# A change to a kernel

A Trainium2 kernel in Tile. Each change is traced through the code before it is run; then its result is given, and at the end why.

## The inputs

From the reference program:

~~~python
D_MODEL = 1024
BATCH = 1
SEQ = 2048
DEPTH = 1
MIX_WIDTH = D_MODEL
MLSTM_HEADS = 4
MLSTM_WIDTH = MIX_WIDTH // 2
MLSTM_V_DIM = MLSTM_WIDTH // MLSTM_HEADS
MLSTM_QK_DIM = MLSTM_V_DIM // 2
QK_WIDTH = MLSTM_HEADS * MLSTM_QK_DIM
QK_CONV = 4
CHUNK = 64
POOL_WIDTH = MIX_WIDTH - MLSTM_WIDTH
POOL_WINDOWS = (2, 4, 8, 16)
POOL_GROUPS = len(POOL_WINDOWS)
POOL_GROUP_DIM = POOL_WIDTH // POOL_GROUPS
D_FF = 2816
FFN_CONV = 3
EPS = 1e-6
SPLITS = (2 * QK_WIDTH,
          2 * QK_WIDTH + MLSTM_WIDTH,
          2 * QK_WIDTH + 2 * MLSTM_WIDTH,
          2 * QK_WIDTH + 2 * MLSTM_WIDTH + 2 * MLSTM_HEADS)
IN_WIDTH = SPLITS[-1] + POOL_WIDTH
kernel_name = "hymba_mlstm_multiscale_pool_convffn"
_drawn_inputs = setup_inputs
def setup_inputs(seed: int = 0) -> dict:
    key = jax.random.key(seed)
    ks = jax.random.split(key, 16)
    f32 = jnp.float32
    nrm = lambda k, shape, s: (jax.random.normal(k, shape, f32) * s).astype(f32)
    f_bias = jnp.broadcast_to(jnp.linspace(3.0, 6.0, MLSTM_HEADS, dtype=f32), (DEPTH, MLSTM_HEADS))
    b_gates = jnp.concatenate([nrm(ks[3], (DEPTH, MLSTM_HEADS), 0.1),
                               f_bias + nrm(ks[4], (DEPTH, MLSTM_HEADS), 0.1)], axis=-1)
    return {
        "x": nrm(ks[0], (BATCH, SEQ, D_MODEL), 1.0),
        "mix_norm": 1.0 + nrm(ks[1], (DEPTH, D_MODEL), 0.02),
        "w_in": nrm(ks[2], (DEPTH, D_MODEL, IN_WIDTH), D_MODEL ** -0.5),
        "b_gates": b_gates,
        "w_qk_conv": nrm(ks[5], (DEPTH, QK_CONV, 2 * QK_WIDTH), QK_CONV ** -0.5),
        "head_norm": 1.0 + nrm(ks[6], (DEPTH, MLSTM_WIDTH), 0.02),
        "w_pool": nrm(ks[7], (DEPTH, POOL_GROUPS, POOL_GROUP_DIM, POOL_GROUP_DIM), POOL_GROUP_DIM ** -0.5),
        "pool_scale": 1.0 + nrm(ks[8], (DEPTH, POOL_WIDTH), 0.02),
        "w_out": nrm(ks[9], (DEPTH, MIX_WIDTH, D_MODEL), MIX_WIDTH ** -0.5),
        "ffn_norm": 1.0 + nrm(ks[10], (DEPTH, D_MODEL), 0.02),
        "w_up": nrm(ks[11], (DEPTH, D_MODEL, 2 * D_FF), D_MODEL ** -0.5),
        "w_ffn_conv": nrm(ks[12], (DEPTH, FFN_CONV, 2 * D_FF), FFN_CONV ** -0.5),
        "b_ffn_conv": nrm(ks[13], (DEPTH, 2 * D_FF), 0.02),
        "w_down": nrm(ks[14], (DEPTH, D_FF, D_MODEL), D_FF ** -0.5),
        "final_norm": 1.0 + nrm(ks[15], (D_MODEL,), 0.02),
    }
def setup_inputs(seed=0):
    import zlib
    import numpy as np
    out = dict(_drawn_inputs(seed))
    spreads = {}
    factors = {'mix_norm': 3.136,
     'head_norm': 8.0,
     'pool_scale': 5.467,
     'ffn_norm': 4.608,
     'b_ffn_conv': 4.582,
     'final_norm': 2.864}
    for name, (base, spread) in spreads.items():
        noise = np.random.default_rng([zlib.crc32(name.encode()), seed]).standard_normal(out[name].shape)
        drawn = base * np.exp(spread * noise) if base else spread * noise
        out[name] = __import__('jax').numpy.asarray(drawn.astype(out[name].dtype))
    for name, factor in factors.items():
        out[name] = (out[name] * factor).astype(out[name].dtype)
    return out
~~~

## The kernel

This version passes the check below. Parts that the changes do not touch are left out, as marked.

~~~python
from contextlib import ExitStack
import concourse.bass as bass
import concourse.tile as tile
from concourse import mybir
F32 = mybir.dt.float32
F32R = mybir.dt.float32r
BF16 = mybir.dt.bfloat16
AF = mybir.ActivationFunctionType
ALU = mybir.AluOpType
AX = mybir.AxisListType
P = 128
SEQ = 2048
D = 1024
KT = D // P
BT = 512
NB = SEQ // BT
TT = BT // P
H = 4
DK = 64
DV = 128
VA = DV + 2
DFF = 2816
NJ = DFF // P
HT = 1024
HTT = HT // P
WINDOWS = (2, 4, 8, 16)
HALO = 16
EPS = 1e-6
V_MIX = 0
V_FFN = V_MIX + KT
V_HEAD = V_FFN + KT
V_PSC = V_HEAD + 4
V_QKC = V_PSC + 4
V_FC = V_QKC + 16
V_FB = V_FC + 2 * NJ * 3
V_BG = V_FB + 2 * NJ
V_N = V_BG + TT * 8
C_ID = 0
C_TRI = C_ID + P
C_TAB = C_TRI + P
# ... lines 41 to 46 stand in the diff
    def add(self, steps, every=1):
        s = [steps, every, 0]
        self.streams.append(s)
        return s
    def tick(self):
        for s in list(self.streams):
            s[2] += 1
            if s[2] >= s[1]:
                s[2] = 0
                if next(s[0], self) is self:
                    self.streams.remove(s)
    def finish(self, *which):
        while any(s in self.streams for s in which or list(self.streams)):
            for s in which or list(self.streams):
                if s in self.streams and next(s[0], self) is self:
                    self.streams.remove(s)
def trunk(tc, x, xT, w_in, w_gate, w_pool, w_out, w_up, w_down, vecs, fin, cst, out):
    nc = tc.nc
    pe, act, dve, pool, sp = nc.tensor, nc.scalar, nc.vector, nc.gpsimd, nc.sync
    def f(ap):
        return ap.bitcast(F32)
    def split_h(h, src, scale=None):
        if scale is None:
            act.copy(out=h, in_=src)
        else:
            act.activation(h, src, AF.Copy, scale=scale)
    def split_l(h, l, src, scale=None):
        if scale is None:
            dve.tensor_tensor(out=l, in0=src, in1=f(h), op=ALU.subtract)
        else:
            dve.scalar_tensor_tensor(out=l, in0=src, scalar=scale, in1=f(h), op0=ALU.mult, op1=ALU.subtract)
    def split(h, l, src, scale=None):
        split_h(h, src, scale)
        split_l(h, l, src, scale)
    def products(o, terms, first=True, last=True):
        n = len(terms)
        for i, ((lh, ll), (rh, rl)) in enumerate(terms):
            pe.matmul(o, lhsT=lh, rhs=rh, start=first and i == 0, stop=False)
            pe.matmul(o, lhsT=lh, rhs=rl, start=False, stop=False)
            pe.matmul(o, lhsT=ll, rhs=rh, start=False, stop=last and i == n - 1)
    def parts(t, *idx):
        return t[(slice(None), 0) + idx], t[(slice(None), 1) + idx]
    sides = Sides()
    tick = sides.tick
    with ExitStack() as ctx:
        con = ctx.enter_context(tc.tile_pool(name="con", bufs=1, side="left"))
        psum = ctx.enter_context(tc.tile_pool(name="ps", bufs=2, space=bass.MemoryType.PSUM))
        dram = ctx.enter_context(tc.tile_pool(name="scr", bufs=1, space=bass.MemoryType.DRAM))
        sml = ctx.enter_context(tc.tile_pool(name="sml", bufs=2, side="left"))
        ctx.enter_context(tc.manual_schedule())
        def big():
            return psum.tile([P, 512], F32, tag="big", name="big", bufs=4)
        def bank(shape):
# ... lines 100 to 110 stand in the diff
            dve.tensor_tensor(out=t, in0=y, in1=y, op=ALU.mult)
            dve.tensor_tensor(out=t, in0=t, in1=v, op=ALU.mult)
            dve.tensor_scalar(t, t, -0.5, 1.5, op0=ALU.mult, op1=ALU.add)
            dve.tensor_tensor(out=y, in0=y, in1=t, op=ALU.mult)
            return y
        vec = con.tile([P, V_N], F32, name="vec")
        ident = con.tile([P, P], F32, name="ident")
        ones = con.tile([P, 1], F32, name="ones")
# ... lines 119 to 124 stand in the diff
        units = []
        for b in range(NB):
            units += [w_in[g, kp] for g in range(4) for kp in range(KT // 2)]
            if b:
                units += [w_out[h, kp] for h in range(2) for kp in range(KT // 2)]
        units += [w_out[h, kp] for h in range(2) for kp in range(KT // 2)]
        raws, whl = {}, {}
        def w_load(n):
            if n < len(units):
                raws[n] = mix.tile([P, 2, 512], F32, tag="wraw", name="wraw", bufs=2)
                sp.dma_start(raws[n], units[n])
# ... lines 136 to 143 left out
        def project(op, evacuate, before=None):
            banks = [None] * 4
            for half in range(2):
                n = used[0]
                used[0] += 2
                step = 0
                for i in range(4):
                    if half == 0:
                        banks[i] = big()
                    for m in range(2):
                        kp = 2 * half + m
                        products(banks[i], [op(whl[n + m], kp, j, i) for j in range(2)], first=kp == 0, last=kp == KT // 2 - 1)
                        if step in (0, 3):
                            w_split_h(n + 2 + step // 3)
                        elif step in (1, 4):
                            w_split_l(n + 2 + step // 3)
                            w_load(n + 4 + step // 3)
                        if half == 1 and m == 1:
                            evacuate(i, banks[i])
                        elif before is not None and half == 1 and m == 0:
                            before(i)
                        tick()
                        step += 1
                del whl[n], whl[n + 1]
        flags = set()
# ... lines 169 to 262 stand in the diff
            pool.memset(C, 0.0)
            pool.memset(f(c_now), 0.0)
            pool.memset(m_now[:, TT:TT + 1], 0.0)
            for t in range(TT):
                pool.memset(f(va[t][:, :, :, DV:]), 0.0)
            yield
# ... lines 269 to 283 stand in the diff
                    return (c[0][:, sl], c[1][:, sl]), a
                return (a[0][:, sl], a[1][:, sl]), c
# ... lines 286 to 297 stand in the diff
            qk = state["qk", b]
            for i in range(4):
# ... lines 300 to 367 stand in the diff
            yield
            dve.scalar_tensor_tensor(out=lf, in0=gt[:, :, 4:8], scalar=0.0, in1=e, op0=ALU.min, op1=ALU.subtract)
# ... lines 370 to 493 stand in the diff
                    for p in range(2):
# ... lines 495 to 504 stand in the diff
                    act.activation(junk, nums[h % 2][:, h // 2, 0:DV], AF.Square, scale=rd[:, h:h + 1], accum_out=ssq[:, h:h + 1])
                yield
                r = yield from rsqrt(ssq, H, 1.0 / DV)
                dve.tensor_tensor(out=rd, in0=rd, in1=r, op=ALU.mult)
# ... lines 509 to 514 stand in the diff
            yield from until("u", b)
            for g, win in enumerate(WINDOWS):
# ... lines 517 to 552 stand in the diff
            def op(w, kp, j, i):
                a = parts(mixT[2 * kp + j])
                sl = slice(i * P, (i + 1) * P)
                return (a[0][:, sl], a[1][:, sl]), parts(w, j)
            for hf in range(2):
                cs = slice(hf * 512, (hf + 1) * 512)
# ... lines 559 to 563 left out
                def before(t):
                    if t == 0:
                        if at is not None:
                            at(hf)
                        load(0)
                        load(1)
                def evacuate(t, o):
                    g = b * TT + t
                    dve.tensor_tensor(out=xr[t], in0=o, in1=xr[t], op=ALU.add)
                    junk = mix.tile([P, 512], BF16, tag="xjunk", name="xjunk")
                    act.activation(junk, xr[t], AF.Square, accum_out=ssq2[:, g, hf:hf + 1])
# ... lines 575 to 582 stand in the diff
                late = [sides.add(pooling(b)), sides.add(heads_out(b))]
            elif b < NB - 1:
                out_proj(b - 1)
                late = [sides.add(pooling(b)), sides.add(heads_out(b))]
            else:
                def at(hf):
                    if hf:
                        sides.add(heads_out(b))
                out_proj(b - 1, at)
                sides.finish()
# ... lines 593 to 598 stand in the diff
        def norm2(hh):
# ... lines 600 to 606 stand in the diff
                    xs[t] = ff1.tile([P, D], F32, tag="xn", name="xn", bufs=3)
                    sp.dma_start(xs[t], x2d[t0 + t])
            def scale(t):
                if t < HTT:
                    pool.tensor_scalar(xs[t], xs[t], r[:, t:t + 1], 1.0, op0=ALU.mult, op1=ALU.mult)
            for t in range(3):
# ... lines 613 to 617 left out
            for t in range(0, HTT, 2):
                yield from until("h2", hh, t // TT)
                sl = slice((t % TT) * P, (t % TT + 2) * P)
# ... lines 621 to 670 left out
        ff2 = tc.alloc_tile_pool(name="ff2", bufs=1, side="left", reuse_waits="tile")
# ... lines 672 to 685 left out
        def acc_load(hh, t):
            acc[hh, t] = ff2.tile([P, D], F32, tag=f"acc{t}", name=f"acc{t}")
# ... lines 688 to 705 left out
        def up(hh, j):
# ... lines 707 to 709 left out
            pre = [ff2.tile([P, 2 + HT], F32, tag="praw", name="praw", bufs=2) for _ in range(2)]
# ... lines 711 to 736 left out
        def down(hh, js):
            n0 = hh * NJ
            ws = [dw.pop(n0 + j) for j in js]
            ha = [acts.pop((hh, j)) for j in js]
            for t in range(HTT):
                sl = slice(t * P, (t + 1) * P)
# ... lines 743 to 749 stand in the diff
                if js[-1] == NJ - 1:
                    sides.add(final(hh, t))
        def final(hh, t):
            a = acc[hh, t]
# ... lines 754 to 760 stand in the diff
            if hh == 0:
                acc_load(1, t)
        def prepare(hh, js):
            for j in js:
                yield from down_split(hh * NJ + j)
                down_load(hh * NJ + j + 2)
# ... lines 767 to 773 left out
        for hh in range(2):
# ... lines 775 to 790 left out
def kernel(**inputs):
# ... lines 792 to 802 left out
    vecs = np.concatenate([
# ... lines 804 to 809 left out
    cst = np.zeros((P, C_N), np.float32)
    cst[:, C_ID:C_ID + P] = np.eye(P)
    cst[:, C_TRI:C_TRI + P] = np.triu(np.ones((P, P)))
    for g, win in enumerate(WINDOWS):
# ... lines 814 to 835 left out
~~~

## The check

Each version is built for the chip and then run in the instruction-level simulator with its race detector on. The run must end, and the outputs must be finite and agree with the reference within bounds. A version can fail by a data race, a semaphore race, a deadlock, NaN or inf, wrong values, a read of memory that it has not written, or a refusal by the build. The simulator fills memory that was never written with NaN and refuses most reads of bytes that still belong to an earlier tile. Tile gives a tile its slot at its first write; tiles of one tag take their slots in the order in which the code first writes them, while other ready work may be reordered; a deadlock over slots is found when the kernel is built.

## Change 1, to the kernel above

~~~diff
--- before.py
+++ after.py
@@ -41,6 +41,7 @@
 C_N = C_TAB + 4 * HALO
 GW = 32
 NTMP = 6
+NEG = -3.0e38
 class Sides:
     def __init__(self):
         self.streams = []
@@ -100,11 +101,18 @@
             return psum.tile(shape, F32, tag="mm", name="mm", bufs=2)
         def nbank(shape):
             return psum.tile(shape, F32, tag="num", name="num", bufs=2)
-        def rsqrt(ssq, n, scale):
+        def exp_ln_tables():
+            act.preload_act_table_set("natural_log_exp_and_others")
+        def wait(n):
+            for _ in range(n):
+                yield
+        def rsqrt(ssq, n, scale, tables=False):
             v = sml.tile([P, n], F32, tag=f"rv{n}", name="rv")
             t = sml.tile([P, n], F32, tag=f"rt{n}", name="rt")
             y = sml.tile([P, n], F32, tag=f"ry{n}", name="ry")
             dve.tensor_scalar(v, ssq, scale, EPS, op0=ALU.mult, op1=ALU.add)
+            if tables:
+                exp_ln_tables()
             act.activation(t, v, AF.Ln)
             act.activation(y, t, AF.Exp, scale=-0.5)
             yield
@@ -119,6 +127,7 @@
         ssq2 = con.tile([P, SEQ // P, 2], F32, name="ssq2")
         x2d = [dram.tile([P, D], F32, name=f"x2d{t}") for t in range(SEQ // P)]
         mix = tc.alloc_tile_pool(name="mix", bufs=1, side="left", reuse_waits="tile")
+        sm1 = tc.alloc_tile_pool(name="sm1", bufs=2, side="right", reuse_waits="tile")
         ph1 = tc.alloc_tile_pool(name="ph1", bufs=1, side="right", reuse_waits="tile")
         hT = [ph1.tile([P, 2, BT], F32R, name=f"hT{k}") for k in range(KT)]
         mixT = [mix.tile([P, 2, BT], F32R, name=f"mixT{k}") for k in range(KT)]
@@ -169,94 +178,117 @@
         def until(*flag):
             while flag not in flags:
                 yield
-        norm_r = {}
+        free = {"mm": 2, "num": 2, "prs": 2, "tmp": NTMP}
+        def take(ring, n=1):
+            while free[ring] < n:
+                yield
+            free[ring] -= n
+        def take_now(ring, n=1):
+            while free[ring] < n:
+                tick()
+            free[ring] -= n
+        def give(ring, n=1):
+            free[ring] += n
+        def tmp():
+            return ph1.tile([P, HALO + BT], F32, tag="tmp", name="tmp", bufs=NTMP)
+        norm_r, norm_R = {}, {}
         def norm_scale(b):
-            sq = sml.tile([P, TT, 2], F32, tag="nsq", name="nsq")
+            sq = sm1.tile([P, TT, 2], F32, tag="nsq", name="nsq")
             for t in range(TT):
                 for i in range(2):
-                    xt = ph1.tile([P, HALO + BT], F32, tag="tmp", name="tmp", bufs=NTMP)
+                    yield from take("tmp")
+                    xt = tmp()
                     sp.dma_start(xt[:, 0:512], x[(b * TT + t) * P:(b * TT + t + 1) * P, i * 512:(i + 1) * 512])
-                    yield
+                    if b or i:
+                        yield from wait(2 if b else 1)
                     junk = ph1.tile([P, 512], BF16, tag="junk", name="junk")
                     act.activation(junk, xt[:, 0:512], AF.Square, accum_out=sq[:, t, i:i + 1])
-            ssq = sml.tile([P, TT], F32, tag="nssq", name="nssq")
+                    give("tmp")
+            ssq = sm1.tile([P, TT], F32, tag="nssq", name="nssq")
             dve.tensor_tensor(out=ssq, in0=sq[:, :, 0], in1=sq[:, :, 1], op=ALU.add)
             r = yield from rsqrt(ssq, TT, 1.0 / D)
-            rs = sml.tile([P, 2, TT], F32, tag="rs", name="rs")
-            rh = sml.tile([P, TT], F32R, tag="rh", name="rh")
+            norm_r[b] = sm1.tile([P, TT], F32, tag="nr", name="nr")
+            rs = sm1.tile([P, 2, TT], F32, tag="rs", name="rs")
+            rh = sm1.tile([P, TT], F32R, tag="rh", name="rh")
+            dve.tensor_copy(norm_r[b], r)
             dve.tensor_copy(rh, r)
             dve.tensor_copy(rs[:, 0], f(rh))
             dve.tensor_tensor(out=rs[:, 1], in0=r, in1=f(rh), op=ALU.subtract)
+            yield
+            yield from take("prs")
             dg = ph1.tile([P, 2, TT, P], F32R, tag="prs", name="prs", bufs=2)
             for i in range(2):
                 dve.tensor_tensor(out=dg[:, i], in0=ident.unsqueeze(1).to_broadcast([P, TT, P]), in1=rs[:, i].unsqueeze(2).to_broadcast([P, TT, P]), op=ALU.mult)
-            yield
+            yield from wait(3)
+            yield from take("mm")
             rp = bank([P, BT])
             for i in range(2):
                 pe.matmul(rp, lhsT=ones_r, rhs=dg[:, i].rearrange("p t c -> p (t c)"), start=i == 0, stop=i == 1)
-            R = ph1.tile([P, BT], F32, tag="R", name="R")
-            act.copy(out=R, in_=rp)
-            norm_r[b] = R
-            yield
+            give("prs")
+            yield
+            norm_R[b] = ph1.tile([P, BT], F32, tag="R", name="R")
+            act.copy(out=norm_R[b], in_=rp)
+            give("mm")
         xts = {}
-        def norm_load(b, k):
+        def x_load(b, k):
             if b < NB and k < KT:
-                xts[b, k] = ph1.tile([P, BT], F32, tag="xT", name="xT", bufs=3)
+                xts[b, k] = ph1.tile([P, BT], F32, tag="xT", name="xT", bufs=2)
                 sp.dma_start(xts[b, k], xT[b, k])
-        def norm_apply(b, ks):
+        def x_split(b, ks):
             for k in ks:
-                z = ph1.tile([P, HALO + BT], F32, tag="tmp", name="tmp", bufs=NTMP)
-                zv = z[:, 0:BT]
-                dve.scalar_tensor_tensor(out=zv, in0=xts.pop((b, k)), scalar=vec[:, V_MIX + k:V_MIX + k + 1], in1=norm_r[b], op0=ALU.mult, op1=ALU.mult)
-                norm_load(b, k + 3)
-                split_h(hT[k][:, 0], zv)
-                yield
-                split_l(hT[k][:, 0], hT[k][:, 1], zv)
-                yield
-        x_first = norm_scale(0)
+                g = vec[:, V_MIX + k:V_MIX + k + 1]
+                xk = xts.pop((b, k))
+                split_h(hT[k][:, 0], xk, g)
+                yield
+                split_l(hT[k][:, 0], hT[k][:, 1], xk, g)
+                flags.add(("x", b, k))
+                x_load(b, k + 2)
+                yield
+        sp.dma_start(vec, vecs)
+        x_load(0, 0)
+        w_load(0)
+        x_load(0, 1)
+        w_load(1)
+        exp_ln_tables()
         sp.dma_start(ident, cst[:, C_ID:C_ID + P])
-        sp.dma_start(vec, vecs)
+        dve.memset(ones, 1.0)
         ones_r = ph1.tile([P, P], F32R, name="ones_r")
-        dve.memset(ones, 1.0)
         dve.tensor_copy(ones_r, ones.to_broadcast([P, P]))
-        for _ in range(6):
-            next(x_first)
-        w_load(0)
-        w_load(1)
-        for k in range(3):
-            norm_load(0, k)
-        for _ in x_first:
-            pass
+        first = x_split(0, range(KT))
+        next(first)
         w_split_h(0)
+        next(first)
         w_split_l(0)
         w_load(2)
-        for _ in norm_apply(0, range(4)):
-            pass
+        next(first)
+        next(first)
         w_split_h(1)
         w_split_l(1)
         w_load(3)
+        for _ in range(4):
+            next(first)
+        sides.add(first)
         tri = ph1.tile([P, P], F32R, name="tri")
-        id4 = ph1.tile([H, H], F32R, name="id4")
-        selp = ph1.tile([H, 2, P], F32R, name="selp")
+        id16 = ph1.tile([16, 16], F32R, name="id16")
+        selp = ph1.tile([16, TT * 2, P], F32R, name="selp")
         tab = ph1.tile([P, 4, HALO], F32, name="tab")
-        zero = ph1.tile([H, P], F32, name="zero")
-        cr = ph1.tile([P, C_N - C_TRI], F32, tag="tmp", name="cr", bufs=NTMP)
-        wgr = ph1.tile([P, KT, GW], F32, tag="tmp", name="wgr", bufs=NTMP)
+        cr = tmp()
+        wgr = tmp()[:, 0:KT * 8].rearrange("p (k c) -> p k c", k=KT)
         wg = ph1.tile([P, KT, GW], F32R, name="wg")
-        wpr = ph1.tile([P, 512], F32, tag="tmp", name="wpr", bufs=NTMP)
+        wpr = tmp()[:, 0:512]
+        free["tmp"] -= 3
         wp = ph1.tile([P, 2, 512], F32R, name="wp")
         qk_halo = ph1.tile([P, 4, 3], F32, name="qk_halo")
         u = [ph1.tile([P, HALO + BT], F32, name=f"u{g}") for g in range(4)]
         C = ph1.tile([P, 2, VA], F32, name="C")
         c_now = ph1.tile([P, 2, 2, VA], F32R, tag="chl", name="chl", bufs=3)
         va = [ph1.tile([P, 2, H, VA], F32R, name=f"va{t}") for t in range(TT)]
-        m_now = sml.tile([H, TT + 1], F32, tag="mrow", name="mrow")
+        m_now = sm1.tile([1, TT + 1, H], F32, tag="mrow", name="mrow")
         def setup():
-            sp.dma_start(cr, cst[:, C_TRI:C_N])
-            sp.dma_start(wgr[:, :, 0:8], w_gate)
+            sp.dma_start(cr[:, 0:C_N - C_TRI], cst[:, C_TRI:C_N])
+            sp.dma_start(wgr, w_gate)
             sp.dma_start(wpr, w_pool)
             pool.memset(f(wg), 0.0)
-            pool.memset(zero, 0.0)
             pool.memset(qk_halo, 0.0)
             for g in range(4):
                 pool.memset(u[g][:, BT:], 0.0)
@@ -269,15 +301,17 @@
             for t in range(TT):
                 dve.tensor_copy(va[t][:, 0, :, DV:DV + 1], ones.to_broadcast([P, H, 1]))
             dve.tensor_copy(tri, cr[:, 0:P])
-            dve.tensor_copy(id4, ident[0:H, 0:H])
-            dve.tensor_copy(selp.rearrange("p a (b d) -> p (a b) d", b=2), ident[0:H, 0:H].unsqueeze(2).to_broadcast([H, H, DK]))
-            dve.tensor_copy(tab, cr[:, C_TAB - C_TRI:].rearrange("p (g c) -> p g c", g=4))
-            split(wg[:, :, 0:8], wg[:, :, 8:16], wgr[:, :, 0:8])
+            dve.tensor_copy(id16, ident[0:16, 0:16])
+            dve.tensor_copy(selp.rearrange("p a (b d) -> p (a b) d", b=2), ident[0:16, 0:16].unsqueeze(2).to_broadcast([16, 16, DK]))
+            dve.tensor_copy(tab, cr[:, C_TAB - C_TRI:C_N - C_TRI].rearrange("p (g c) -> p g c", g=4))
+            split(wg[:, :, 0:8], wg[:, :, 8:16], wgr)
             yield
             split(wp[:, 0], wp[:, 1], wpr)
-            yield
-        def in_op(channels):
+            give("tmp", 3)
+            yield
+        def in_op(b, channels):
             def op(w, kp, j, i):
+                assert ("x", b, 2 * kp + j) in flags
                 a, c = parts(hT[2 * kp + j]), parts(w, j)
                 sl = slice(i * P, (i + 1) * P)
                 if channels:
@@ -286,12 +320,14 @@
             return op
         state = {}
         def gates(b):
+            take_now("mm")
             gp = bank([GW, BT])
             for k in range(KT):
                 for i in range(2):
                     pe.matmul(gp, lhsT=wg[:, k], rhs=hT[k][:, i], start=k == 0 and i == 0, stop=k == KT - 1 and i == 1)
             gl = ph1.tile([16, BT], F32, tag="gl", name="gl")
             act.copy(out=gl, in_=gp[0:16])
+            give("mm")
             state["gl", b] = gl
             tick()
         def conv(b):
@@ -300,68 +336,81 @@
                 yield from until("qkp", b, i)
                 pre, y = state.pop(("pre", b, i))
                 tap = [vec[:, V_QKC + 4 * i + n:V_QKC + 4 * i + n + 1] for n in range(4)]
-                dve.tensor_copy(pre[:, 0:3], qk_halo[:, i])
                 for n in (2, 1, 0):
                     dve.scalar_tensor_tensor(out=y, in0=pre[:, n:n + BT], scalar=tap[n], in1=y, op0=ALU.mult, op1=ALU.add)
                 dve.tensor_copy(qk_halo[:, i], pre[:, BT:BT + 3])
+                yield
                 act.activation(pre[:, 0:BT], y, AF.Sigmoid)
-                yield
+                if i == 3:
+                    exp_ln_tables()
+                yield
+                give("tmp", 2)
                 dve.scalar_tensor_tensor(out=qk[:, i], in0=y, scalar=1.0 if i < 2 else DK ** -0.5, in1=pre[:, 0:BT], op0=ALU.mult, op1=ALU.mult)
                 yield
             flags.add(("qk", b))
         def in_phase(b):
             def qk_out(i, o):
+                if b == 0:
+                    sides.finish(scale_0)
                 if i == 0:
                     state["qk", b] = ph1.tile([P, 4, BT], F32, tag="qk", name="qk")
                     sides.add(conv(b))
-                pre = ph1.tile([P, HALO + BT], F32, tag="tmp", name="tmp", bufs=NTMP)
-                y = ph1.tile([P, HALO + BT], F32, tag="tmp", name="tmp", bufs=NTMP)
-                act.copy(out=pre[:, 3:3 + BT], in_=o)
-                act.activation(y[:, 0:BT], o, AF.Copy, scale=vec[:, V_QKC + 4 * i + 3:V_QKC + 4 * i + 4])
+                take_now("tmp", 2)
+                pre, y = tmp(), tmp()
+                dve.tensor_copy(pre[:, 0:3], qk_halo[:, i])
+                dve.tensor_tensor(out=pre[:, 3:3 + BT], in0=o, in1=norm_R[b], op=ALU.mult)
+                act.activation(y[:, 0:BT], pre[:, 3:3 + BT], AF.Copy, scale=vec[:, V_QKC + 4 * i + 3:V_QKC + 4 * i + 4])
                 state["pre", b, i] = pre, y[:, 0:BT]
                 flags.add(("qkp", b, i))
             def v_out(t, o):
-                split(va[t][:, 0, :, 0:DV], va[t][:, 1, :, 0:DV], o.rearrange("p (h c) -> p h c", h=H))
+                split(va[t][:, 0, :, 0:DV], va[t][:, 1, :, 0:DV], o.rearrange("p (h c) -> p h c", h=H), norm_r[b][:, t:t + 1])
                 flags.add(("v", b, t))
             def o_out(t, o):
                 s = ph1.tile([P, 512], F32, tag=f"so{t}", name=f"so{t}")
-                act.activation(s, o, AF.Exp, scale=-1.0)
-                dve.tensor_scalar(s, s, 1.0, 1.0, op0=ALU.mult, op1=ALU.add)
-                dve.reciprocal(s, s)
+                act.activation(s, o, AF.Copy, scale=norm_r[b][:, t:t + 1])
                 state["so", b, t] = s
-                flags.add(("o", b, t))
+                if t == TT - 1:
+                    for s in range(TT):
+                        act.activation(state["so", b, s], state["so", b, s], AF.Sigmoid)
+                    exp_ln_tables()
+                    flags.add(("o", b))
             def u_out(g, o):
                 dve.tensor_copy(u[g][:, 0:HALO], u[g][:, BT:BT + HALO])
-                act.copy(out=u[g][:, HALO:], in_=o)
-            project(in_op(True), qk_out)
+                dve.tensor_tensor(out=u[g][:, HALO:], in0=o, in1=norm_R[b], op=ALU.mult)
+            project(in_op(b, True), qk_out)
             gates(b)
             sides.add(chain(b))
             sides.add(heads(b))
-            project(in_op(False), v_out)
+            project(in_op(b, False), v_out)
+            flags.add(("v", b))
+            project(in_op(b, False), o_out)
             if b + 1 < NB:
                 sides.add(norm_scale(b + 1))
-            flags.add(("v", b))
-            project(in_op(False), o_out)
             if b + 1 < NB:
-                for k in range(3):
-                    norm_load(b + 1, k)
+                for k in range(2):
+                    x_load(b + 1, k)
             def before(i):
                 if i == 0 and b + 1 < NB:
-                    sides.add(norm_apply(b + 1, range(KT)))
-            project(in_op(True), u_out, before)
+                    sides.add(x_split(b + 1, range(KT)))
+            project(in_op(b, True), u_out, before)
             flags.add(("u", b))
         def chain(b):
-            nonlocal c_now, m_now
+            nonlocal m_now
             gl = state.pop(("gl", b))
+            yield from take("mm", 2)
+            yield
             gp = bank([P, TT, 16])
             for t in range(TT):
                 pe.transpose(out=gp[:, t], in_=gl[:, t * P:(t + 1) * P], identity=ident[0:16, 0:16])
-            gt = sml.tile([P, TT, 8], F32, tag="gt", name="gt")
-            dve.tensor_tensor(out=gt, in0=gp[:, :, 8:16], in1=vec[:, V_BG:V_BG + TT * 8].rearrange("p (t c) -> p t c", t=TT), op=ALU.add)
+            yield
+            gt = sm1.tile([P, TT, 8], F32, tag="gt", name="gt")
+            dve.tensor_copy(gt, gp[:, :, 8:16])
             dve.tensor_tensor(out=gt, in0=gp[:, :, 0:8], in1=gt, op=ALU.add)
-            lf = sml.tile([P, TT, H], F32, tag="lf", name="lf")
-            lfs = sml.tile([P, 2, TT, H], F32R, tag="lfs", name="lfs")
-            e = sml.tile([P, TT, H], F32, tag="lfe", name="lfe")
+            dve.tensor_tensor(out=gt, in0=gt, in1=norm_r[b].unsqueeze(2).to_broadcast([P, TT, 8]), op=ALU.mult)
+            dve.tensor_tensor(out=gt, in0=gt, in1=vec[:, V_BG:V_BG + TT * 8].rearrange("p (t c) -> p t c", t=TT), op=ALU.add)
+            lf = sm1.tile([P, TT, H], F32, tag="lf", name="lf")
+            lfs = sm1.tile([P, 2, TT, H], F32R, tag="lfs", name="lfs")
+            e = sm1.tile([P, TT, H], F32, tag="lfe", name="lfe")
             act.activation(e, gt[:, :, 4:8], AF.Abs)
             act.activation(e, e, AF.Exp, scale=-1.0)
             act.activation(e, e, AF.Ln, bias=ones)
@@ -370,124 +419,146 @@
             split_h(lfs[:, 0], lf)
             yield
             split_l(lfs[:, 0], lfs[:, 1], lf)
-            yield
-            bp = bank([P, TT, H])
-            pe.matmul(bp, lhsT=tri, rhs=lfs[:, 0], start=True, stop=False)
-            pe.matmul(bp, lhsT=tri, rhs=lfs[:, 1], start=False, stop=True)
-            bs = sml.tile([P, TT, H], F32, tag="bs", name="bs")
-            w = sml.tile([P, TT, H], F32, tag="w", name="w")
+            yield from wait(2)
+            bp = bank([P, TT * H])
+            for i in range(2):
+                pe.matmul(bp, lhsT=tri, rhs=lfs[:, i].rearrange("p t h -> p (t h)"), start=i == 0, stop=i == 1)
+            yield
+            bs = sm1.tile([P, TT * H], F32, tag="bs", name="bs")
+            w = sm1.tile([P, TT * H], F32, tag="w", name="w")
             dve.tensor_copy(bs, bp)
-            dve.tensor_tensor(out=w, in0=gt[:, :, 0:4], in1=bs, op=ALU.subtract)
-            yield
-            wt = bank([H, TT, P])
-            for c in range(TT):
-                pe.transpose(out=wt[:, c], in_=w[:, c], identity=ident)
-            bl = bank([H, TT])
-            for c in range(TT):
-                pe.matmul(bl[:, c:c + 1], lhsT=bs[:, c], rhs=ident[:, P - 1:P], start=True, stop=True)
-            M = ph1.tile([H, TT, P], F32, tag="M", name="M")
-            mr = sml.tile([H, TT + 1], F32, tag="mrow", name="mrow")
-            yield
-            dve.tensor_copy(mr[:, 0:1], m_now[:, TT:TT + 1])
+            dve.tensor_tensor(out=w.rearrange("p (t h) -> p t h", t=TT), in0=gt[:, :, 0:4], in1=bs.rearrange("p (t h) -> p t h", t=TT), op=ALU.subtract)
+            yield from wait(2)
+            wt = bank([16, P])
+            pe.transpose(out=wt, in_=w, identity=ident)
+            bl = bank([1, 16])
+            pe.matmul(bl, lhsT=ident[:, P - 1:P], rhs=bs, start=True, stop=True)
+            yield
+            ml = sm1.tile([16, P], F32, tag="ml", name="ml", bufs=1)
+            br = sm1.tile([1, TT, H], F32, tag="br", name="br")
+            dve.tensor_tensor_scan(ml, wt, ones[0:16].to_broadcast([16, P]), initial=NEG, op0=ALU.max, op1=ALU.mult)
+            dve.tensor_copy(br.rearrange("p t h -> p (t h)"), bl)
+            yield from wait(2)
+            mp = bank([1, TT, H])
+            pe.transpose(out=mp.rearrange("p t h -> p (t h)"), in_=ml[:, P - 1:P], identity=ident[0:16, 0:16])
+            yield
+            mr = sm1.tile([1, TT + 1, H], F32, tag="mrow", name="mrow")
+            dve.tensor_copy(mr[:, 0], m_now[:, TT])
+            for h in range(H):
+                dve.tensor_tensor_scan(mr[:, 1:, h], mp[:, :, h], br[:, :, h], initial=m_now[:, TT, h:h + 1], op0=ALU.max, op1=ALU.add)
             m_now = mr
-            for c in range(TT):
-                dve.tensor_tensor_scan(M[:, c], wt[:, c], zero, initial=mr[:, c:c + 1], op0=ALU.max, op1=ALU.add)
-                dve.tensor_tensor(out=mr[:, c + 1:c + 2], in0=bl[:, c:c + 1], in1=M[:, c, P - 1:P], op=ALU.add)
-                if c == 1:
-                    yield
-            yield
-            mt = bank([P, TT, H])
-            for c in range(TT):
-                pe.transpose(out=mt[:, c], in_=M[:, c], identity=ident[0:H, 0:H])
-            em = sml.tile([P, TT, H], F32, tag="em", name="em")
-            dve.tensor_tensor(out=em, in0=mt, in1=bs, op=ALU.add)
-            act.activation(em, em, AF.Exp, scale=-1.0)
+            yield from wait(2)
+            mc = bank([16, 1])
+            pe.matmul(mc, lhsT=mr[:, 0:TT].rearrange("p t h -> p (t h)"), rhs=ones[0:1], start=True, stop=True)
+            yield
+            m = sm1.tile([16, 1], F32, tag="m", name="m")
+            ng = sm1.tile([16, P], F32, tag="ng", name="ng", bufs=1)
+            nm = ph1.tile([16, 2, P], F32R, tag="nm", name="nm")
+            er = sm1.tile([16, P], F32, tag="er", name="er", bufs=1)
+            es = ph1.tile([16, 2, P], F32R, tag="es", name="es")
+            dve.tensor_copy(m, mc)
+            dve.tensor_scalar(ng, ml, m, -1.0, op0=ALU.max, op1=ALU.mult)
+            act.activation(er, ng, AF.Exp, bias=m)
+            dve.tensor_copy(nm[:, 0], ng)
+            dve.tensor_tensor(out=nm[:, 1], in0=ng, in1=f(nm[:, 0]), op=ALU.subtract)
+            yield
+            dve.tensor_copy(es[:, 0], er)
+            dve.tensor_tensor(out=es[:, 1], in0=er, in1=f(es[:, 0]), op=ALU.subtract)
+            mt = bank([P, 16])
+            pe.transpose(out=mt, in_=ng, identity=ident[0:16, 0:16])
+            yield
+            em = sm1.tile([P, 16], F32, tag="em", name="em")
+            dve.tensor_tensor(out=em, in0=mt, in1=bs, op=ALU.subtract)
+            act.activation(em, em, AF.Exp)
+            give("mm", 2)
             state["em", b] = em
             yield
             yield from until("qk", b)
             yield from until("v", b)
-            qk = state.pop(("qk", b))
             for c in range(TT):
-                sl = slice(c * P, (c + 1) * P)
-                nm = ph1.tile([H, 2, P], F32R, tag="nm", name="nm")
-                er = ph1.tile([H, P], F32, tag="er", name="er")
-                es = ph1.tile([H, 2, P], F32R, tag="es", name="es")
-                act.activation(er, M[:, c], AF.Exp, scale=-1.0, bias=mr[:, c:c + 1])
-                dve.tensor_scalar(nm[:, 0], M[:, c], -1.0, 0.0, op0=ALU.mult, op1=ALU.add)
-                dve.scalar_tensor_tensor(out=nm[:, 1], in0=M[:, c], scalar=-1.0, in1=f(nm[:, 0]), op0=ALU.mult, op1=ALU.subtract)
-                dve.tensor_copy(es[:, 0], er)
-                dve.tensor_tensor(out=es[:, 1], in0=er, in1=f(es[:, 0]), op=ALU.subtract)
-                yield
-                mb = bank([P, H, P])
-                for h in range(H):
-                    for i in range(2):
-                        pe.matmul(mb[:, h], lhsT=id4[:, h:h + 1].to_broadcast([H, P]), rhs=nm[:, i], start=i == 0, stop=i == 1)
-                dm = ph1.tile([P, H, P], F32, tag="dm", name="dm")
-                for h in range(H):
-                    act.activation(dm[:, h], mb[:, h], AF.Exp, bias=w[:, c, h:h + 1])
-                eb = bank([P, 2, P])
-                for p in range(2):
-                    for i in range(2):
-                        pe.matmul(eb[:, p], lhsT=selp[:, p], rhs=es[:, i], start=i == 0, stop=i == 1)
-                qs = ph1.tile([P, 2, P], F32, tag="qs", name="qs")
-                qss = ph1.tile([P, 2, 2, P], F32R, tag="qss", name="qss", bufs=2)
-                dec = sml.tile([P, 2], F32, tag="dec", name="dec")
-                dve.tensor_copy(dec, eb[:, :, P - 1])
-                dve.tensor_tensor(out=qs, in0=qk[:, 0:2, sl], in1=eb, op=ALU.mult)
-                split_h(qss[:, 0], qs)
-                yield
-                ek = sml.tile([P, H], F32, tag="ek", name="ek")
-                dve.tensor_copy(ek, dm[:, :, P - 1])
-                pool.affine_select(out=dm, in_=dm, pattern=[[0, H], [1, P]], compare_op=ALU.is_ge, fill=0.0, base=0, channel_multiplier=-1)
-                split_l(qss[:, 0], qss[:, 1], qs)
-                kt = bank([P, 2, P])
-                for p in range(2):
-                    pe.transpose(out=kt[:, p], in_=qk[:, 2 + p, sl], identity=ident)
-                kw = ph1.tile([P, H, DK], F32, tag="kw", name="kw")
-                kws = ph1.tile([P, 2, 2, P], F32R, tag="kws", name="kws")
-                qks = ph1.tile([P, 2, 4, P], F32R, tag="qks", name="qks")
-                split_h(qks[:, 0], qk[:, :, sl])
-                dve.tensor_tensor(out=kw, in0=kt.rearrange("p a (b d) -> p (a b) d", b=2), in1=ek.unsqueeze(2).to_broadcast([P, H, DK]), op=ALU.mult)
-                split_h(kws[:, 0], kw.rearrange("p (a b) d -> p a (b d)", a=2))
-                yield
-                split_l(qks[:, 0], qks[:, 1], qk[:, :, sl])
-                split_l(kws[:, 0], kws[:, 1], kw.rearrange("p (a b) d -> p a (b d)", a=2))
-                yield
-                sb = [bank([P, 2, P]) for _ in range(2)]
-                for h in range(H):
-                    q = slice((h % 2) * DK, (h % 2 + 1) * DK)
-                    products(sb[h % 2][:, h // 2], [((qks[q, 0, 2 + h // 2], qks[q, 1, 2 + h // 2]), (qks[q, 0, h // 2], qks[q, 1, h // 2]))])
-                pr = ph1.tile([P, H, P], F32, tag="pr", name="pr")
-                prs = ph1.tile([P, 2, H, P], F32R, tag="prs", name="prs", bufs=2)
+                yield from chunk(b, c, w, nm, es)
+        def chunk(b, c, w, nm, es):
+            nonlocal c_now
+            qk = state["qk", b]
+            sl = slice(c * P, (c + 1) * P)
+            yield from take("mm", 2)
+            mb = bank([P, H, P])
+            for h in range(H):
+                n = c * H + h
                 for i in range(2):
-                    dve.tensor_tensor(out=pr[:, i::2], in0=sb[i], in1=dm[:, i::2], op=ALU.mult)
-                split_h(prs[:, 0], pr)
-                yield
-                c_old = c_now
-                c_now = ph1.tile([P, 2, 2, VA], F32R, tag="chl", name="chl", bufs=3)
-                cl = [nbank([P, 2, VA]) for _ in range(2)]
-                for p in range(2):
-                    products(cl[p], [(parts(kws, p), parts(va[c], slice(2 * p, 2 * p + 2)))])
-                split_l(prs[:, 0], prs[:, 1], pr)
-                state["pq", b, c] = prs, qss, c_old
-                flags.add(("pq", b, c))
-                for p in range(2):
-                    for i in range(2):
-                        q = slice(i * DK, (i + 1) * DK)
-                        dve.scalar_tensor_tensor(out=C[q, p], in0=C[q, p], scalar=dec[q, p:p + 1], in1=cl[p][q, i], op0=ALU.mult, op1=ALU.add)
-                split_h(c_now[:, 0], C)
-                yield
-                split_l(c_now[:, 0], c_now[:, 1], C)
-                if c < TT - 1:
-                    yield
+                    pe.matmul(mb[:, h], lhsT=id16[:, n:n + 1].to_broadcast([16, P]), rhs=nm[:, i], start=i == 0, stop=i == 1)
+            eb = bank([P, 2, P])
+            for p in range(2):
+                for i in range(2):
+                    pe.matmul(eb[:, p], lhsT=selp[:, 2 * c + p], rhs=es[:, i], start=i == 0, stop=i == 1)
+            qks = ph1.tile([P, 2, 4, P], F32R, tag="qks", name="qks")
+            split_h(qks[:, 0], qk[:, :, sl])
+            yield
+            dm = ph1.tile([P, H, P], F32, tag="dm", name="dm")
+            for h in range(H):
+                n = c * H + h
+                act.activation(dm[:, h], mb[:, h], AF.Exp, bias=w[:, n:n + 1])
+            qs = ph1.tile([P, 2, P], F32, tag="qs", name="qs")
+            qss = ph1.tile([P, 2, 2, P], F32R, tag="qss", name="qss", bufs=2)
+            dec = sm1.tile([P, 2], F32, tag="dec", name="dec")
+            dve.tensor_copy(dec, eb[:, :, P - 1])
+            dve.tensor_tensor(out=qs, in0=qk[:, 0:2, sl], in1=eb, op=ALU.mult)
+            split_l(qks[:, 0], qks[:, 1], qk[:, :, sl])
+            split_h(qss[:, 0], qs)
+            kt = bank([P, 2, P])
+            for p in range(2):
+                pe.transpose(out=kt[:, p], in_=qk[:, 2 + p, sl], identity=ident)
+            yield
+            ek = sm1.tile([P, H], F32, tag="ek", name="ek")
+            dve.tensor_copy(ek, dm[:, :, P - 1])
+            pool.affine_select(out=dm, in_=dm, pattern=[[0, H], [1, P]], compare_op=ALU.is_ge, fill=0.0, base=0, channel_multiplier=-1)
+            kw = ph1.tile([P, H, DK], F32, tag="kw", name="kw")
+            kws = ph1.tile([P, 2, 2, P], F32R, tag="kws", name="kws")
+            dve.tensor_tensor(out=kw, in0=kt.rearrange("p a (b d) -> p (a b) d", b=2), in1=ek.unsqueeze(2).to_broadcast([P, H, DK]), op=ALU.mult)
+            split_h(kws[:, 0], kw.rearrange("p (a b) d -> p a (b d)", a=2))
+            split_l(qss[:, 0], qss[:, 1], qs)
+            sb = [bank([P, 2, P]) for _ in range(2)]
+            for h in range(H):
+                q = slice((h % 2) * DK, (h % 2 + 1) * DK)
+                products(sb[h % 2][:, h // 2], [((qks[q, 0, 2 + h // 2], qks[q, 1, 2 + h // 2]), (qks[q, 0, h // 2], qks[q, 1, h // 2]))])
+            yield
+            split_l(kws[:, 0], kws[:, 1], kw.rearrange("p (a b) d -> p a (b d)", a=2))
+            yield from take("prs")
+            pr = ph1.tile([P, H, P], F32, tag="pr", name="pr")
+            prs = ph1.tile([P, 2, H, P], F32R, tag="prs", name="prs", bufs=2)
+            for i in range(2):
+                dve.tensor_tensor(out=pr[:, i::2], in0=sb[i], in1=dm[:, i::2], op=ALU.mult)
+            give("mm", 2)
+            split_h(prs[:, 0], pr)
+            yield
+            split_l(prs[:, 0], prs[:, 1], pr)
+            yield from take("num", 2)
+            cl = [nbank([P, 2, VA]) for _ in range(2)]
+            for p in range(2):
+                products(cl[p], [(parts(kws, p), parts(va[c], slice(2 * p, 2 * p + 2)))])
+            yield
+            c_old = c_now
+            c_now = ph1.tile([P, 2, 2, VA], F32R, tag="chl", name="chl", bufs=3)
+            for p in range(2):
+                for i in range(2):
+                    q = slice(i * DK, (i + 1) * DK)
+                    dve.scalar_tensor_tensor(out=C[q, p], in0=C[q, p], scalar=dec[q, p:p + 1], in1=cl[p][q, i], op0=ALU.mult, op1=ALU.add)
+            give("num", 2)
+            split_h(c_now[:, 0], C)
+            state["pq", b, c] = prs, qss, c_old
+            yield
+            split_l(c_now[:, 0], c_now[:, 1], C)
+            flags.add(("pq", b, c))
+            if c:
+                yield from until("h", b, c - 1)
         def heads(b):
             for c in range(TT):
                 yield from until("pq", b, c)
-                yield from until("o", b, c)
+                yield from until("o", b)
+                yield from take("num", 2)
+                yield
                 prs, qss, c_old = state.pop(("pq", b, c))
                 so, em = state["so", b, c], state["em", b]
-                den = sml.tile([P, H], F32, tag="den", name="den")
-                ssq = sml.tile([P, H], F32, tag="hssq", name="hssq")
                 nums = []
                 for i in range(2):
                     nb = nbank([P, 2, VA])
@@ -495,10 +566,16 @@
                         h, q = 2 * p + i, slice(i * DK, (i + 1) * DK)
                         products(nb[:, p], [(parts(prs, h), parts(va[c], h)),
                                             ((qss[q, 0, p], qss[q, 1, p]), (c_old[q, 0, p], c_old[q, 1, p]))])
-                    act.activation(den[:, i::2], nb[:, :, DV], AF.Abs)
                     nums.append(nb)
-                dve.tensor_tensor(out=den, in0=den, in1=em[:, c], op=ALU.max)
-                rd = sml.tile([P, H], F32, tag="rd", name="rd")
+                give("prs")
+                flags.add(("h", b, c))
+                yield
+                den = sm1.tile([P, H], F32, tag="den", name="den")
+                ssq = sm1.tile([P, H], F32, tag="hssq", name="hssq")
+                rd = sm1.tile([P, H], F32, tag="rd", name="rd")
+                for i in range(2):
+                    act.activation(den[:, i::2], nums[i][:, :, DV], AF.Abs)
+                dve.tensor_tensor(out=den, in0=den, in1=em[:, c * H:(c + 1) * H], op=ALU.max)
                 dve.reciprocal(rd, den)
                 for h in range(H):
                     junk = ph1.tile([P, P], BF16, tag="hjunk", name="hjunk")
@@ -509,6 +586,7 @@
                 for h in range(H):
                     s = so[:, h * P:(h + 1) * P]
                     dve.scalar_tensor_tensor(out=s, in0=nums[h % 2][:, h // 2, 0:DV], scalar=rd[:, h:h + 1], in1=s, op0=ALU.mult, op1=ALU.mult)
+                give("num", 2)
                 yield
             flags.add(("hs", b))
         def pooling(b):
@@ -517,36 +595,47 @@
                 s, m, lo = u[g], 1, HALO - win + 1
                 while m < win:
                     lo += m
-                    n = ph1.tile([P, HALO + BT], F32, tag="tmp", name="tmp", bufs=NTMP)
+                    yield from take("tmp")
+                    n = tmp()
                     pool.tensor_tensor(out=n[:, lo:], in0=s[:, lo:], in1=s[:, lo - m:HALO + BT - m], op=ALU.add)
+                    if m > 1:
+                        give("tmp")
                     s, m = n, 2 * m
                     yield
+                yield from take("prs")
                 if b == 0:
                     dve.tensor_tensor(out=s[:, HALO:2 * HALO], in0=s[:, HALO:2 * HALO], in1=tab[:, g], op=ALU.mult)
-                d = ph1.tile([P, HALO + BT], F32, tag="tmp", name="tmp", bufs=NTMP)
-                dve.scalar_tensor_tensor(out=d[:, 0:BT], in0=s[:, HALO:], scalar=1.0 / win, in1=u[g][:, HALO:], op0=ALU.mult, op1=ALU.subtract)
+                dve.scalar_tensor_tensor(out=s[:, HALO:], in0=s[:, HALO:], scalar=1.0 / win, in1=u[g][:, HALO:], op0=ALU.mult, op1=ALU.subtract)
                 ds_ = ph1.tile([P, 2, BT], F32R, tag="prs", name="prs", bufs=2)
-                split_h(ds_[:, 0], d[:, 0:BT])
-                yield
-                split_l(ds_[:, 0], ds_[:, 1], d[:, 0:BT])
-                yield
+                split_h(ds_[:, 0], s[:, HALO:])
+                yield
+                split_l(ds_[:, 0], ds_[:, 1], s[:, HALO:])
+                give("tmp")
+                yield from wait(2)
+                yield from take("num")
                 o = nbank([P, BT])
                 gs = slice(g * P, (g + 1) * P)
                 products(o, [((wp[:, 0, gs], wp[:, 1, gs]), parts(ds_))])
+                give("prs")
+                yield
                 split_h(mixT[4 + g][:, 0], o, vec[:, V_PSC + g:V_PSC + g + 1])
                 yield
                 split_l(mixT[4 + g][:, 0], mixT[4 + g][:, 1], o, vec[:, V_PSC + g:V_PSC + g + 1])
+                give("num")
                 yield
         def heads_out(b):
             yield from until("hs", b)
             hs = [state.pop(("so", b, t)) for t in range(TT)]
             for h in range(H):
+                yield from take("mm")
                 pt = bank([P, BT])
                 for t in range(TT):
                     pe.transpose(out=pt[:, t * P:(t + 1) * P], in_=hs[t][:, h * P:(h + 1) * P], identity=ident)
+                yield
                 split_h(mixT[h][:, 0], pt, vec[:, V_HEAD + h:V_HEAD + h + 1])
                 yield
                 split_l(mixT[h][:, 0], mixT[h][:, 1], pt, vec[:, V_HEAD + h:V_HEAD + h + 1])
+                give("mm")
                 yield
         def out_proj(b, at=None):
             xr = {}
@@ -575,8 +664,8 @@
                     sp.dma_start(x2d[g][:, cs], xr[t])
                     load(t + 2)
                 project(op, evacuate, before)
-        sides.add(norm_apply(0, range(4, KT)))
         sides.add(setup())
+        scale_0 = sides.add(norm_scale(0))
         for b in range(NB):
             in_phase(b)
             if b == 0:
@@ -593,6 +682,7 @@
                 sides.add(pooling(b))
                 sides.finish()
         ph1.release()
+        sm1.release()
         ff1 = tc.alloc_tile_pool(name="ff1", bufs=1, side="right", reuse_waits="tile")
         h2 = [[ff1.tile([P, 2, 512], F32R, name=f"h2_{k}_{a}") for a in range(2)] for k in range(KT)]
         praw_halo = ff1.tile([P, 2 * NJ, 2], F32, name="praw_halo")
@@ -600,7 +690,7 @@
             t0 = hh * HTT
             s = sml.tile([P, HTT], F32, tag="s2", name="s2")
             dve.tensor_tensor(out=s, in0=ssq2[:, t0:t0 + HTT, 0], in1=ssq2[:, t0:t0 + HTT, 1], op=ALU.add)
-            r = yield from rsqrt(s, HTT, 1.0 / D)
+            r = yield from rsqrt(s, HTT, 1.0 / D, tables=True)
             xs = {}
             def fetch(t):
                 if t < HTT:
@@ -743,7 +833,7 @@
                 a = acc[hh, t]
                 for hf in range(2):
                     cs = slice(hf * 512, (hf + 1) * 512)
-                    o = nbank([P, 512])
+                    o = (nbank, bank)[hf]([P, 512])
                     products(o, [((q[:, 0, sl], q[:, 1, sl]), (w[:, 0, cs], w[:, 1, cs])) for q, w in zip(ha, ws)])
                     dve.tensor_tensor(out=a[:, cs], in0=o, in1=a[:, cs], op=ALU.add)
                     tick()
@@ -754,7 +844,7 @@
             ssq = sml.tile([P, 1], F32, tag="fssq", name="fssq")
             junk = ff2.tile([P, D], BF16, tag="y", name="y", bufs=5)
             act.activation(junk, a, AF.Square, accum_out=ssq)
-            r = yield from rsqrt(ssq, 1, 1.0 / D)
+            r = yield from rsqrt(ssq, 1, 1.0 / D, tables=hh == 0 or t == 0)
             dve.scalar_tensor_tensor(out=a, in0=a, scalar=r, in1=fing, op0=ALU.mult, op1=ALU.mult)
             g = hh * HTT + t
             sp.dma_start(out[g * P:(g + 1) * P, :], a)
~~~

### Trace

1. The hunks, in order.
 - `NEG` is added. `rsqrt` gains `tables`, and `exp_ln_tables` and `wait` appear.
 - Pool `sm1` (bufs=2, right side) is opened before `ph1` and released after it.
 - Counters `free` guard the rings mm 2, num 2, prs 2 and tmp 6.
 - `norm_scale` now leaves `norm_r` (per token) and `norm_R` (broadcast). `x_split` splits the unnormalised x times gain into `hT`, and the norm is applied when a projection is evacuated.
 - Setup: `id16`, `selp` [16,8,128]; `zero` and `id4` go; `m_now` becomes [1,5,4].
 - `in_phase`: PSUM reads with `norm_R` or `norm_r`; Sigmoid replaces Exp plus reciprocal.
 - `chain`: a 16-row scan over all chunks; `chunk` carries the per-chunk work.
 - `heads`, `pooling`, `heads_out`: take and give are added; pooling writes in place.
 - The tail: `scale_0`, `sm1.release()`, and `down` alternates `num` and `mm`.

2. Gate algebra. Old: M is a running max of w and the incoming m, and m_next = bl + M_last. New: `ml` = scan with max, then times 1, from NEG, over each row n = c*4+h. `mr[:, 1:, h]` = max(state, mp[c]) + br[c], seeded with `m_now[:, TT, h]`. That is the same recurrence. `mc` is a matmul of lhsT [1,16] with ones [1,1], giving [16,1], K=1. ng = -max(ml, m) = -M. er = exp(ng + m), as before. em: old exp(-(M+bs)), new exp(mt - bs) with mt = -M; equal. The values agree.

3. Row order. `w` flat is t*4+h, so the transpose [128,16] to [16,128] puts row n = c*4+h. In `chunk`, n = c*H + h indexes `id16` and `w[:, n:n+1]`. `selp` viewed as (a b) = 16 copies column n over 64 lanes, so `selp[:, 2c+p]` covers n = 4c+2p and 4c+2p+1, heads 2p and 2p+1. Consistent. `cr`: C_TAB-C_TRI = 128, C_N-C_TRI = 192, inside 528 columns. `wgr`: 8*8 = 64 columns. Both fit.

4. Does the scale commute? h = x*g*r. The q, k and u channels sit on partitions with tokens on the free axis, so `norm_R` [P,BT] multiplies correctly. v and o have tokens on partitions, so `norm_r[b][:, t:t+1]` is right. gt = (sum)*r + bias is right, since bias follows the multiply. `wg` GW=32: columns 16 to 31 are zero, and `gp[0:16]` is used.

5. Start-up. `first` has 16 yields. Resumption 1 splits h of k0; 2 does l of k0, sets the flag and loads k2; 3 and 4 handle k1; four more handle k2 and k3. The `xT` ring has bufs=2: loads (0,0) and (0,1) are first writes, and (0,2) follows the reads of k0. Each `next` ends at a yield, so k3's flag is set by resumption 8. `first` goes into sides with half of the k tiles done. The first project half uses kp 0 and 1, so k 0 to 3, with 8 ticks; the second half needs k4 from kp=2 at tick 8. k4's l comes at tick 2, k7's at tick 8. So all eight flags are set before half 1, and the assert holds. For b+1, `before(0)` adds x_split in half 1 at i=0, m=0. Does it overwrite `hT` early?

6. `before(0)` runs after products for kp=2, i=0, followed by ticks. Half 1 has 8 steps: i=0..3, m=0..1. Tick after step 0 starts splitting `hT[0]`, whose last reader is half 0 and is already emitted. Resumption count: step 0 gives h of k0, step 7 gives l of k3. `hT[4..7]` begin at resumption 9, after the project. Within a project k0 to k3 are read only with kp 0 and 1, in half 0. The data is safe. Next phase: half 0 of b+1 needs flags for k0 to k3; resumption 8 at step 7 sets ("x",b+1,3). For b=0 `out_proj` is not run between, so this exact count matters: it holds. Half 1 then needs k4 to k7, set over 8 more ticks. `x_load` at k+2 runs only with `k < KT`.

7. norm_scale(0) and `qk_out`. `sides.finish(scale_0)` runs before `norm_R[0]` is read. `scale_0` is a stream list. `finish(*which)` advances only it. Could it loop for ever? It takes tmp: 3 are held by setup until its `give`. Setup has 3 yields, and runs over ticks before evacuation i=0 (half 1, m=1, tick index 9). Even if setup still held 3, norm_scale needs one at a time and gives it back. It takes "prs" and "mm", free then at 2 each. It ends. After the final statement the generator ends without a yield, handled by `next(..., self)`.

8. Does norm_scale(0) read `ones_r` and `ident` after they are written? `ident` is loaded before, `ones` memset precedes `ones_r`. `vec` is loaded first. Fine. `norm_R` tag "R" has bufs=1: norm_scale(b+1) first-writes R after `project(o)`. Readers of `norm_R[b]`: `u_out` in the following project, evaluated at evacuation in half 1. The dictionary holds a separate key, but the slot is one. If norm_scale(b+1) emits `act.copy(out=norm_R[b+1])` before `u_out` of block b emits its reads, the slot would be needed while the old tile is still to be read.

9. Count the ticks. `sides.add(norm_scale(b+1))` comes after the o project. The u project has 16 ticks: evacuations at ticks 10, 12, 14 and 16 (before the tick). norm_scale for b>=1: 8 loads with `wait(2)` each, so 16 yields before the Square of the last. The 16th tick of the u project is the 16th resumption: it reaches the 16th yield. `u_out(3)` comes before that 16th tick. rsqrt's yields, wait(3) and more come later. So R is rewritten after `u_out(3)`. Extra advances: `take_now` ticks only in `gates` and `qk_out`, not here. Closed with room. It must also finish before `qk_out` of b+1: from resumption 17, rsqrt yield, yield, wait(3), yield, about 6 to 8, and the first `qk_out` reads at tick 9 of the next project when b=0.

10. Tally it for b=1, with no out_proj between phases 0 and 1. Resumption 17: last Square, rsqrt up to its yield. 18: to the yield after rs. 19: take prs (if free), dg, wait 1; 20, 21: wait; 22: take mm, matmul, yield; 23: R copied. Evacuation i=0 in half 1 sits after steps 0..3 of half 0 and others. Half 0 has 8 ticks, half 1 step 0 one more, so 9 ticks precede `qk_out(0)`: total resumptions 16+9 = 25. R is set at 23 if neither mm nor prs nor tmp is blocked. Slack is two. But does chain/heads hold mm? `chain(0)` and `chunk` take mm 2 at a time, and `sides.finish(scale_0)` is guarded with b == 0 only.

11. When mm is short, `norm_R[1]` would be missing and a KeyError would stop the build. Phase 0's late streams: `late = [pooling(0), heads_out(0)]` are added after in_phase(0) and the next in_phase follows. The chain gives 2 and, after at least a yield, chunk takes 2 again: give in one resumption (pr), then yields, and the next chunk's take comes three or more resumptions later. Chunk holds mm for mb tick, dm tick, sb tick, pr tick: 3 gaps, then frees for about 3. norm_scale, at resumption 22, may be delayed up to 3 ticks, giving R at 26. That exceeds 25 unless alignment is kind.

12. Alignment. `gates(0)` ticks once; chain(0) is added after it. Ticks from there: v project 16, o project 16, then u project. Chain: r1 take and yield; r2 transposes; r3 gt to the yield after split_h (the yield before `lf`: r3 ends there, r4 next); r5 split_l, r6 wait; r7 bp; r8 w; r9; r10 wt, bl; r11 scan; r12; r13 mp; r14 mr; r15; r16 mc; r17 ng; r18 mt; r19 em; r20 the `until`s, met, since v ended at 16 and qk's conv is done around then. Chunk 0: r20 take, r21 dm, r22 sb, r23 pr with give, r24 cl, r25 C, r26 pq, then c=1 take in r26. Chunk 1: mm held r26 to r29; its end r32 with `until("h",0,0)`. heads: "o" is flagged at o's last evacuation, before tick 32. heads c=0 emits `h` at r34 or so (take num at 32 or 33, yield, numerators next). Chunk 2 takes at r32, then 38, when h of the previous is set.

13. norm_scale(1) is added after tick 32, so resumption 22 is tick 54. Chunk 2: 32 to 35, chunk 3: 38 to 41, perhaps slipped a few by num waits against heads. The chain for block 0 ends near tick 44 to 50. Chain(1) is added only after the qk project. heads_out(0) is added after tick 48 and takes mm singly, and it waits for "hs", so it leaves one of two. So mm is free at 54. prs at tick 51: chunk and heads hold at most 2, pooling(0) takes one in turn while heads use ends near 50. Pooling holds one prs for about 4 ticks, and with heads finished one remains. tmp at ticks 33 to 48: conv is over, 6 are free and pooling begins only after 48. It closes, with modest slack.

14. Later blocks have out_proj between phases: two projects add 32 ticks, so slack is large. Does `late` finish before `mixT` is read? For the last block `sides.finish()` guards that; for the earlier blocks it rests on the ticks of the in_phase between.

15. tmp in phase b: `take_now` of 2 for each qk_out, up to 4 pairs = 8 over 6 slots, given back by conv after 2 ticks; if pooling waits it holds at most 2 and frees itself. No ring cycle: pooling holding tmp waits on prs, which heads give; heads wait on num, held by chunk only within one resumption.
 In chunk, take prs while holding mm: prs is given by heads, pooling or norm_scale. Heads need "o", flagged by the main stream. At tick 26 chunk 1 takes the second prs at 29; chunk 2 is held by `until("h")`. The main stream's `take_now("mm")` in gates(b+1) comes after chain(b). No cycle appears.

16. Operands. Tile slot order: `norm_r[b]` "nr" bufs=2; `nm` and `es` are first written before the previous chain's last reads are emitted? chain(b+1) starts after chain(b) reads end, given the ticks in step 13. The partition starts are 0 or 64. `mp` and `br` scans use strided [1,4] PSUM and SBUF inputs, only one PSUM input each. `em` has mt in PSUM and bs in SBUF. `gt` copies one half first, so no double PSUM input. Sigmoid tables: each Sigmoid batch is followed by `exp_ln_tables()`; a compile pass loads needed sets in any case.

17. `chl` bufs=3: c_now, c_old for heads; `until("h", b, c-1)` bounds it. At c=0 of the next block, heads(b) c=3 must have been emitted before the third new tile; the wait at c=1 for ("h", b+1, 0) covers it. PSUM: big 4, mm 2, num 2 = 8 banks, each tile within 2 KiB (`[P,2,130]` is 1040 bytes). `down` gives `num` and `mm` one tile each, fine. In SBUF, dropping one `xT` (2 KiB) and `M` (2 KiB) pays for `selp` (4 KiB); the sml tiles moved to `sm1`, so growth is small, though `ff1` gets `sm1` back first. `so` for b+1 (bufs=1) is first written in o_out(b+1), after heads_out(b).

18. Weighed: every algebraic rewrite agrees, and the counters cover the ring slots. The riskiest new access is the `norm_R[1]` read in `qk_out`, which is closed by the tick count of steps 10 to 13 (23 against 25). The remaining doubt is in tick alignment and in table preloading. The forecast is that the version passes.

Verdict before the run: it passes the check (chance of passing: 75 in 100).

### Result

The version passed the check.

## Why change 1 passed

A near version read memory that it had not written, or went out of bounds:

~~~text
RuntimeError: Attempt to read data for sbuf tensor hT2_99 (id: 12) accessed memory that's uninitialized
~~~

From that version to this one:

~~~diff
--- before.py
+++ after.py
@@ -242,4 +242,5 @@
                 yield
                 split_l(hT[k][:, 0], hT[k][:, 1], xk, g)
+                flags.add(("x", b, k))
                 x_load(b, k + 2)
                 yield
@@ -265,4 +266,6 @@
         w_split_l(1)
         w_load(3)
+        for _ in range(4):
+            next(first)
         sides.add(first)
         tri = ph1.tile([P, P], F32R, name="tri")
@@ -307,6 +310,7 @@
             give("tmp", 3)
             yield
-        def in_op(channels):
+        def in_op(b, channels):
             def op(w, kp, j, i):
+                assert ("x", b, 2 * kp + j) in flags
                 a, c = parts(hT[2 * kp + j]), parts(w, j)
                 sl = slice(i * P, (i + 1) * P)
@@ -374,11 +378,11 @@
                 dve.tensor_copy(u[g][:, 0:HALO], u[g][:, BT:BT + HALO])
                 dve.tensor_tensor(out=u[g][:, HALO:], in0=o, in1=norm_R[b], op=ALU.mult)
-            project(in_op(True), qk_out)
+            project(in_op(b, True), qk_out)
             gates(b)
             sides.add(chain(b))
             sides.add(heads(b))
-            project(in_op(False), v_out)
+            project(in_op(b, False), v_out)
             flags.add(("v", b))
-            project(in_op(False), o_out)
+            project(in_op(b, False), o_out)
             if b + 1 < NB:
                 sides.add(norm_scale(b + 1))
@@ -389,5 +393,5 @@
                 if i == 0 and b + 1 < NB:
                     sides.add(x_split(b + 1, range(KT)))
-            project(in_op(True), u_out, before)
+            project(in_op(b, True), u_out, before)
             flags.add(("u", b))
         def chain(b):
~~~

The easiest place to break is the first projection of block 0. In half 0, `kp = 2 * half + m` is 0 or 1, so `op` reads `hT[0]` to `hT[3]`. Each k takes two resumptions of `x_split`, and a projection step ticks the streams only once.

Before `sides.add(first)` there are four separate `next(first)` calls, which finish k0 and k1. `for _ in range(4): next(first)` adds k2 and k3, so all of half 0 is written before it is read. Its eight ticks then finish k4 to k7 before half 1.

The near version lacked that loop. Its kp=1 step comes after one tick, when only the high half of `hT[2]` had been written, yet `products` also reads `parts(hT[2])[1]`. The message names `hT2_99`, which fits. That the low half was the bytes refused is likely, since the message gives no address.

For b+1, `before(0)` starts `x_split` with eight ticks left, which is exactly k0 to k3.

The deciding rule is from the code: emission order must put the write before the read. Tile orders the accesses it sees and cannot supply a write emitted later. The new flag and `assert ("x", b, 2 * kp + j) in flags` check this while building. They add no order themselves.

On a chip. No chip run of this version is shown, and a pass in the simulator leaves that open.

The trace in hindsight. The forecast was right. Step 5 decided it: eight resumptions, then k7 at tick 8. Step 6's eight resumptions for b+1 are also correct.
Step 12 is false at "Chunk 2 takes at r32": chunk 1 waits for h of chunk 0, set at 33, so chunk 2 takes at 34.
Step 13 is false at "32 to 35, chunk 3: 38 to 41": recounting gives 34 to 37 and 44 to 47. "with heads finished one remains" is false: chunk 3 and pooling hold both at 51, heads give one at 52, so `norm_R[1]` arrives at 24, not 23, still before 25.
Step 15 is false at "only within one resumption": the chunk takes num in one and gives it in the next.
Step 17 is false at "before the third new tile; the wait at c=1": with three slots, the second new `chl` tile of block b+1, written at c=1 before that wait, reuses the `c_old` that heads(b) c=3 reads. What covers it is that chain(b+1) is added only after the next qk project: for b=0, heads c=3 emits that read at tick 52, and chain(1) is added after tick 64.
The pass settles the `norm_R[1]` doubt.

To carry over. When a producer is moved into a stepped side stream, count the resumptions it needs against the ticks emitted before each first read, including both high and low halves. Begin with the first block, where no earlier project has advanced the stream.
